# A change to a kernel

A Trainium2 kernel in raw Bass. Each change is traced through the code before it is run; then its result is given, and at the end why.

## The inputs

From the reference program:

~~~python
D_MODEL = 1024
BATCH = 1
SEQ = 1024
DEPTH = 1
DEC_BATCH = 8
DEC_SEQ = 4
PAST_LEN = 256
PAGE_SIZE = 128
HEAD_DIM = 64
N_HEADS = D_MODEL // HEAD_DIM
H_A = N_HEADS // 2
H_B = N_HEADS - H_A
KVH_B = 2
GROUP_B = H_B // KVH_B
IDX_HEADS = 8
IDX_DIM = 64
PATTERNS = ((128, 1), (512, 4), (2048, 16))
MAX_WINDOW = 2048
BAND = 128
TOPK_MAX = 256
QBLOCK = 128
ROPE_THETA = 500000.0
ROPE_DIM = HEAD_DIM // 4
D_FF = -(-8 * D_MODEL // (3 * 256)) * 256
EPS = 1e-6
PROJ_SIZES = (H_A * HEAD_DIM, H_A * HEAD_DIM, H_A * HEAD_DIM,
              H_B * HEAD_DIM, KVH_B * HEAD_DIM, KVH_B * HEAD_DIM,
              IDX_HEADS * IDX_DIM, IDX_DIM, IDX_HEADS)
PROJ_WIDTH = sum(PROJ_SIZES)
kernel_name = "hybrid_dilated_dsa_decoder_step"
_drawn_inputs = setup_inputs
def setup_inputs(seed: int = 0) -> dict:
    key = jax.random.key(seed)
    ks = jax.random.split(key, 24)
    f32 = jnp.float32
    n_pages = PAST_LEN // PAGE_SIZE
    n_pool = (5 * DEC_BATCH * n_pages + 3) // 4
    win_buf = min(MAX_WINDOW, PAST_LEN)
    nrm = lambda k, shape, scale=1.0: jax.random.normal(k, shape, f32) * scale
    gain = lambda k, shape: 1.0 + 0.02 * jax.random.normal(k, shape, f32)
    perm = jax.random.permutation(ks[8], n_pool)
    page_table = perm[:DEC_BATCH * n_pages].reshape(DEC_BATCH, n_pages).astype(jnp.int32)
    return {
        "x_prompt": nrm(ks[0], (BATCH, SEQ, D_MODEL)),
        "x_sample": nrm(ks[1], (DEC_BATCH, DEC_SEQ, D_MODEL)),
        "state_win_k": nrm(ks[2], (DEPTH, DEC_BATCH, win_buf, H_A, HEAD_DIM)),
        "state_win_v": nrm(ks[3], (DEPTH, DEC_BATCH, win_buf, H_A, HEAD_DIM)),
        "cache_k": nrm(ks[4], (DEPTH, n_pool, PAGE_SIZE, KVH_B, HEAD_DIM)),
        "cache_v": nrm(ks[5], (DEPTH, n_pool, PAGE_SIZE, KVH_B, HEAD_DIM)),
        "cache_idx_k": nrm(ks[6], (DEPTH, n_pool, PAGE_SIZE, IDX_DIM)),
        "page_table": page_table,
        "c_prompt": nrm(ks[7], (BATCH, D_MODEL)),
        "c_sample": nrm(ks[9], (DEC_BATCH, D_MODEL)),
        "w_ada": nrm(ks[10], (DEPTH, D_MODEL, 6 * D_MODEL), 0.5 * D_MODEL ** -0.5),
        "b_ada": nrm(ks[11], (DEPTH, 6 * D_MODEL), 0.02),
        "norm1_g": gain(ks[12], (DEPTH, D_MODEL)),
        "w_in": nrm(ks[13], (DEPTH, D_MODEL, PROJ_WIDTH), D_MODEL ** -0.5),
        "q_norm_a": gain(ks[14], (DEPTH, HEAD_DIM)),
        "k_norm_a": gain(ks[15], (DEPTH, HEAD_DIM)),
        "q_norm_b": gain(ks[16], (DEPTH, HEAD_DIM)),
        "k_norm_b": gain(ks[17], (DEPTH, HEAD_DIM)),
        "w_out": nrm(ks[18], (DEPTH, D_MODEL, D_MODEL), D_MODEL ** -0.5),
        "norm2_g": gain(ks[19], (DEPTH, D_MODEL)),
        "w_gate_up": nrm(ks[20], (DEPTH, D_MODEL, 2 * D_FF), D_MODEL ** -0.5),
        "w_down": nrm(ks[21], (DEPTH, D_FF, D_MODEL), D_FF ** -0.5),
    }
def setup_inputs(seed=0):
    import zlib
    import numpy as np
    out = dict(_drawn_inputs(seed))
    spreads = {}
    factors = {'norm1_g': 2.882,
     'q_norm_a': 8.0,
     'k_norm_a': 3.037,
     'q_norm_b': 8.0,
     'k_norm_b': 2.856,
     'norm2_g': 8.0}
    for name, (base, spread) in spreads.items():
        noise = np.random.default_rng([zlib.crc32(name.encode()), seed]).standard_normal(out[name].shape)
        drawn = base * np.exp(spread * noise) if base else spread * noise
        out[name] = __import__('jax').numpy.asarray(drawn.astype(out[name].dtype))
    for name, factor in factors.items():
        out[name] = (out[name] * factor).astype(out[name].dtype)
    return out
~~~

## The kernel

This version passes the check below. Parts that the changes do not touch are left out, as marked.

~~~python
from contextlib import ExitStack
import numpy as np
import concourse.bass as bass
from concourse import mybir
F32 = mybir.dt.float32
F32R = mybir.dt.float32r
BF16 = mybir.dt.bfloat16
U32 = mybir.dt.uint32
U8 = mybir.dt.uint8
I32 = mybir.dt.int32
ALU = mybir.AluOpType
ACT = mybir.ActivationFunctionType
AX = mybir.AxisListType
P = 128
D = 1024
KD = D // P
SEQ = 1024
# ... lines 18 to 20 left out
TOK = SEQ + NSAMP
THIRD = TOK // 3
NTILE = SEQ // P
HD = 64
PAST = 256
NEWW = PAST + NSAMP
DFF = 2816
NF = DFF // P
EPS = 1e-6
# ... lines 30 to 33 left out
IDXT = list(range(2, NTILE))
ROPE_H = 8
QA, KA, VA, QB, KB, VB, IQ, IK, IW, PROJ = 0, 512, 1024, 1536, 2048, 2176, 2304, 2816, 2880, 2888
PERS_END = 20480
# ... lines 38 to 95 left out
    def at(self, name, shape, dt, off):
        size = int(np.prod(shape[1:])) * {F32: 4, F32R: 4, BF16: 2, U32: 4, U8: 1, I32: 4}[dt]
        self.end = off + (size + 31) // 32 * 32
        assert self.end <= self.size, (name, self.end)
        return self.nc.alloc_sbuf_tensor_at(name, list(shape), dt, offset=self.base + off)
def build(nc, A):
    T = Tensors(nc)
    ctx = ExitStack()
    with ctx:
        def sem(name):
            return ctx.enter_context(nc.semaphore(name))
        bank = [ctx.enter_context(nc.psum_tensor(f"bank{b}", [P, 512], F32)) for b in range(4)]
        wide = [ctx.enter_context(nc.psum_tensor(f"wide{b}", [P, 1024], F32)) for b in range(2)]
        ident = T.at("ident", [P, P], F32, 0)
# ... lines 110 to 118 left out
        S = dict(T=T, sem=sem, bank=bank, wide=wide, ident=ident, causal=causal, ones=ones, modT=modT,
# ... lines 120 to 124 left out
def front(nc, A, S):
    T, sem, bank, wide = S["T"], S["sem"], S["bank"], S["wide"]
    ident, causal, ones, modT, vecT = S["ident"], S["causal"], S["ones"], S["modT"], S["vecT"]
# ... lines 128 to 326 left out
    with nc.Block() as block:
# ... lines 328 to 389 left out
        def _(pe):
# ... lines 391 to 408 left out
            for th in range(3):
                dst = wide[th // 2][:, 512 * (th % 2):512 * (th % 2) + THIRD]
# ... lines 411 to 431 left out
            def project(n):
# ... lines 433 to 437 left out
                for t in range(NTILE + 1):
# ... lines 439 to 445 left out
                    dst = bank[u % 2][:, 0:w]
# ... lines 447 to 451 left out
            def indexer():
# ... lines 453 to 466 left out
                for h in range(8):
# ... lines 468 to 477 left out
                    for a, i in enumerate(IDXT):
# ... lines 479 to 481 left out
                        L = (i + 1) * P
# ... lines 483 to 490 left out
            def sample_indexer(fill):
# ... lines 492 to 495 left out
                pe.transpose(bank[2][0:HD, 256:288], ikn[0:NSAMP, NTILE, :],
                             ident[0:NSAMP, 0:NSAMP]).then_inc(sx_tr, 1)
# ... lines 498 to 540 left out
        def _(act):
# ... lines 542 to 548 left out
            for t in range(NTILE + 1):
                rows = P if t < NTILE else NSAMP
                act.wait_ge(x_tr, 2 * t + 1)
                act.activation(xT[:, 0:4, t * P:t * P + rows],
                               bank[2][:].rearrange("p (k n) -> p k n", k=4)[:, :, 0:rows],
                               ACT.Copy).then_inc(x_lowT, 1)
# ... lines 555 to 559 left out
            for th in range(3):
                act.wait_ge(ssq_mm, (th + 1) * KD)
                act.activation(rstd[:, th * THIRD:(th + 1) * THIRD],
                               wide[th // 2][:, 512 * (th % 2):512 * (th % 2) + THIRD], ACT.Sqrt,
                               scale=1.0 / D, bias=EPS).then_inc(rstd_sd, 1)
            def ada_evac(a):
# ... lines 566 to 568 left out
                act.activation(modn[:, a % 2, :], bank[2][0:9, 0:WCH], ACT.Copy).then_inc(ada_nat, 1)
            def split_w(n):
# ... lines 571 to 580 left out
                act.activation(whi[:, c % 2, :, 0:w], raw[:, n % 3, :, 0:w], ACT.Copy).then_inc(whi_done, 1)
            def root(u):
                if u >= 0 and normed(u):
                    act.wait_ge(ss_ready, norm_before[u] + 1)
                    act.activation(sd[:, u % 4, 0:heads(u)], ss[:, u % 4, 0:heads(u)], ACT.Sqrt,
                                   scale=1.0 / HD, bias=EPS).then_inc(sd_ready, 1)
            def unit(u):
# ... lines 588 to 591 left out
                if kd == "iq":
                    act.activation(iqn[:, t, col - IQ:col - IQ + 256], src[:, 0:256], ACT.Copy).then_inc(unit_read, 1)
                elif kd == "ik":
                    act.activation(ikn[:, t, :], src[:, 0:HD], ACT.Copy)
                    act.activation(iw[:, t, :], src[:, HD:HD + 8], ACT.Copy,
                                   scale=float(8 ** -0.5 * HD ** -0.5)).then_inc(unit_read, 1)
# ... lines 598 to 609 left out
            for th in range(3):
                for k in range(KD):
                    act.wait_ge(xn_ready, th * KD + k + 1)
                    cols = slice(th * THIRD, (th + 1) * THIRD)
                    act.activation(xhi[:, k, cols], xnorm[:, k, cols], ACT.Copy).then_inc(xhi_done, 1)
# ... lines 615 to 626 left out
            act.activation(kk[:], ikn[:, 0:NTILE, :].unsqueeze(2).to_broadcast([P, NTILE, 2, HD]),
                           ACT.Copy).then_inc(ik_split, 1)
            def iq_high(h):
                if h >= 2:
                    act.wait_ge(tr_fill, 4 + 2 * (h - 1))
                act.activation(qst[:, h % 2, :, 0, :], iqn[:, 2:NTILE, h * HD:(h + 1) * HD],
                               ACT.Copy).then_inc(iq_hi, 1)
            iq_high(0)
            for keys in (ikH, ikL):
                for half in range(2):
                    fills += 1
                    act.wait_ge(tr_fill, fills)
                    act.activation(keys[:, half * 512:(half + 1) * 512], bank[2 + (fills - 1) % 2][:],
                                   ACT.Copy).then_inc(tr_out, 1)
            n = 0
            for h in range(8):
                if h + 1 < 8:
                    iq_high(h + 1)
                for part in range(2):
# ... lines 646 to 650 left out
                    act.activation(iqT[:, h % 2, part * 512:part * 512 + w], bank[2 + (fills - 1) % 2][:, 0:w],
                                   ACT.Copy).then_inc(tr_out, 1)
                for a, i in enumerate(IDXT):
# ... lines 654 to 656 left out
                    L = (i + 1) * P
                    act.activation(relu[:, n % 2, 0:L], wide[n % 2][:, 0:L], ACT.Relu).then_inc(ix_relu, 1)
# ... lines 659 to 679 left out
        def _(pool):
# ... lines 681 to 684 left out
            for th in range(3):
                for k in range(KD):
                    pool.wait_ge(xhi_done, th * KD + k + 1)
                    cols = slice(th * THIRD, (th + 1) * THIRD)
# ... lines 689 to 764 left out
        def _(v):
# ... lines 766 to 781 left out
            for th in range(3):
                cols = slice(th * THIRD, (th + 1) * THIRD)
                v.wait_ge(rstd_sd, th + 1)
                v.reciprocal(rstd[:, cols], rstd[:, cols]).then_inc(rstd_done, 1)
            for th in range(3):
                cols = slice(th * THIRD, (th + 1) * THIRD)
# ... lines 788 to 808 left out
            for th in range(3):
                cols = slice(th * THIRD, min((th + 1) * THIRD, SEQ))
                for k in range(KD):
                    v.tensor_scalar(xnorm[:, k, cols], xnorm[:, k, cols], sc1[:, k, 0:1], modT[:, k, 0:1],
                                    ALU.mult, ALU.add).then_inc(xn_ready, 1)
# ... lines 814 to 817 left out
            for h in range(8):
                for a, i in enumerate(IDXT):
                    L = (i + 1) * P
                    v.wait_ge(ix_relu, n + 1)
                    dst = sco[:, ioff[a]:ioff[a] + L]
                    if h == 0:
                        v.tensor_scalar(dst, relu[:, n % 2, 0:L], iw[:, i, h:h + 1], None,
                                        ALU.mult).then_inc(ix_acc, 1)
                    else:
                        v.wait_ge(ix_acc, n - 5)
                        v.scalar_tensor_tensor(out=dst, in0=relu[:, n % 2, 0:L], scalar=iw[:, i, h:h + 1], in1=dst,
                                               op0=ALU.mult, op1=ALU.add).then_inc(ix_acc, 1)
# ... lines 830 to 858 left out
            def causal_scores():
# ... lines 860 to 868 left out
                for a, r, o, w in tiles():
                    link(v.tensor_scalar(junk[0:r, o:o + w], sco[0:r, o:o + w], 0.0, 0.0, ALU.is_ge, ALU.add,
                                         accum_out=cnt[0:r, a:a + 1]))
            def orient():
# ... lines 873 to 875 left out
                link(v.tensor_scalar(sgn[:], flag[:], 2.0, -1.0, ALU.mult, ALU.add))
                link(v.tensor_tensor(kp[:], flag[:], tk[:, 1, :], ALU.mult))
                joined()
                link(v.tensor_tensor(kp[:], kp[:], tk[:, 2, :], ALU.add))
                for a, r, o, w in tiles():
                    link(v.tensor_scalar(sig[0:r, o:o + w], sco[0:r, o:o + w], sgn[0:r, a:a + 1], None, ALU.mult))
# ... lines 882 to 891 left out
            def count(b, group):
                if group == 0:
                    joined()
                for a, r, o, w in tiles():
                    if a in ((4, 5) if group == 0 else (0, 1, 2, 3, 6)):
                        link(v.tensor_scalar(junk[0:r, o:o + w], sig[0:r, o:o + w], cand[0:r, a:a + 1].bitcast(F32),
                                             0.0, ALU.is_ge, ALU.add, accum_out=cnt[0:r, a:a + 1]))
            def decide(b):
# ... lines 900 to 907 left out
                else:
                    link(v.tensor_tensor(flag[:], cand[:].bitcast(F32), sgn[:], ALU.mult))
            def select(a, r, o, w):
                joined()
                link(v.tensor_scalar(selG[0:r, 0:w], sco[0:r, o:o + w], flag[0:r, a:a + 1], 0.0, ALU.is_gt, ALU.add,
                                     accum_out=cnt[0:r, a:a + 1]))
# ... lines 914 to 919 left out
                link(v.scalar_tensor_tensor(out=sig[0:r, o:o + w], in0=sig[0:r, o:o + w], scalar=kp[0:r, a:a + 1],
                                            in1=selE[0:r, 0:w], op0=ALU.is_le, op1=ALU.mult))
# ... lines 922 to 925 left out
                dst = mask_sb[:] if a == 6 else mask_b[:, moff[IDXT[a]]:moff[IDXT[a]] + w]
                link(v.tensor_scalar(dst, sig[0:r, o:o + w], -NEG, None, ALU.mult))
# ... lines 928 to 933 left out
            def search(slot):
                while n_steps - len(steps) < -(-n_steps * (slot + 1) // n_slots):
                    steps.pop(0)()
# ... lines 937 to 943 left out
            def scale(u):
                if u >= NIDX and normed(u):
                    nh = heads(u)
                    v.wait_ge(sd_ready, norm_before[u] + 1)
                    v.reciprocal(rs[:, u % 4, 0:nh], sd[:, u % 4, 0:nh]).then_inc(rs_done, 1)
                    v.wait_ge(rs_done, norm_before[u] + 1)
                    for h in range(nh):
                        x = ubuf[:, u % 4, h * HD:(h + 1) * HD]
                        last = v.scalar_tensor_tensor(out=x, in0=x, scalar=rs[:, u % 4, h:h + 1],
                                                      in1=gains[:, GAIN[kind(u)], :], op0=ALU.mult, op1=ALU.mult)
                    last.then_inc(unit_norm, 1)
            for n in range(ada_at + 3, len(order)):
                if n in ada_no:
                    ada_bias(ada_no[n])
                else:
                    for t in range(NTILE + 1):
# ... lines 960 to 962 left out
                        scale(u - 1)
            scale(len(units) - 1)
            assert not steps
            joined()
def attention(nc, A, S):
    T, sem, bank, wide = S["T"], S["sem"], S["bank"], S["wide"]
    ident, mask_b, moff = S["ident"], S["mask_b"], S["moff"]
    oT = T.at("oT", [P, KD, TOK], F32, PERS_END)
    S["oT"] = oT
    qS = T.at("qS", [P, 2, SEQ], F32R, T.end)
    kH = T.at("kH", [P, 2, SEQ], F32R, T.end)
# ... lines 974 to 981 stand in the diff
    pL.append(T.at("pL1", [P, 8, 4, P], F32R, T.end))
    qn = T.at("qn", [P, 2, NTILE, P], F32, T.end)
    kn = T.at("kn", [P, 2, NTILE, P], F32, T.end)
    vn = T.at("vn", [P, 2, NTILE, P], F32, T.end)
    qst = T.at("qst2", [P, NTILE, 2, HD], F32R, T.end)
# ... lines 987 to 996 stand in the diff
        return h % 2 if mixer_a(h) else (h - 8) // 4
    def kbuild(h):
        return mixer_a(h) or h in (8, 12)
    def vbuild(h):
        return mixer_a(h) or h in (8, 9, 12, 13)
    def ksrc(h):
        if mixer_a(h):
            return (h // 2) % 2, slice(HD * (h % 2), HD * (h % 2) + HD)
        return 0, slice(HD * ((h - 8) // 4), HD * ((h - 8) // 4) + HD)
    kb_before = [sum(kbuild(g) for g in range(h)) for h in range(NH + 1)]
    vb_before = [sum(vbuild(g) for g in range(h)) for h in range(NH + 1)]
    last_k_user = {h: max(g for g in range(h) if kbuf(g) == kbuf(h)) for h in range(1, NH) if kbuild(h)
                   and any(kbuf(g) == kbuf(h) for g in range(h))}
    fills = []
    def setup_fills(h):
        r = [("q", h, 0), ("q", h, 1)]
        if kbuild(h):
            r += [("k", h, 0), ("k", h, 1), ("l", h, 0), ("l", h, 1)]
        return r
# ... lines 1016 to 1029 stand in the diff
    def by_act(f):
        return f[0] == "p" or f[2] == 0
    def by_dve(f):
        return f[0] == "p" or f[2] == 1
    act_before = [sum(by_act(f) for f in fills[:x]) for x in range(len(fills) + 1)]
# ... lines 1035 to 1040 stand in the diff
    q_hi = sem("q_hi")
    q_lo = sem("q_lo")
    k_hi = sem("k_hi")
    k_lo = sem("k_lo")
    v_hi = sem("v_hi")
    v_lo = sem("v_lo")
    zeroed = sem("zeroed")
    filled = sem("filled")
    act_out = sem("act_out")
    dve_out = sem("dve_out")
# ... lines 1051 to 1059 stand in the diff
        def _(sp):
            sp.dma_start(mask_a[:], A["mask_a"]).then_inc(mask_in, 16)
            for p in range(NH // 2):
                if p >= 2:
                    sp.wait_ge(q_lo, 2 * (p - 1))
                    if p <= 4:
                        sp.wait_ge(k_lo, 2 * (p - 1))
                        sp.wait_ge(v_lo, 2 * (p - 1))
                src = A["scr_q"][0:SEQ, p * P:(p + 1) * P].rearrange("(t p) c -> p t c", p=P)
                sp.dma_start(qn[:, p % 2], src).then_inc(q_in[p % 2], 16)
                if p < 4:
                    for dst, win in ((kn, A["win_k_p"]), (vn, A["win_v_p"])):
                        src = win[0, 0, :, 2 * p:2 * p + 2, :].rearrange("(t p) h d -> p t (h d)", p=P)
                        sp.dma_start(dst[:, p % 2], src).then_inc(kv_in[p % 2], 16)
                elif p == 4:
                    for dst, rows in ((kn, A["k_p"]), (vn, A["v_p"])):
                        src = rows[0, 0].rearrange("(t p) h d -> p t (h d)", p=P)
                        sp.dma_start(dst[:, 0], src).then_inc(kv_in[0], 16)
        def wait_q(e, h):
            p = h // 2
            e.wait_ge(q_in[p % 2], 16 * (p // 2 + 1))
        def wait_kv(e, h):
            p = min(h // 2, 4)
            e.wait_ge(kv_in[p % 2], 32 * (p // 2 + 1))
        @block.gpsimd
# ... lines 1085 to 1097 stand in the diff
                r, cols = ksrc(h)
                if kbuild(h):
                    pool.wait_ge(k_hi, kb_before[h] + 1)
                    pool.tensor_tensor(lst[:], kn[:, r, :, cols].unsqueeze(2).to_broadcast([P, NTILE, 2, HD]),
                                       kst[:].bitcast(F32), ALU.subtract).then_inc(k_lo, 1)
                if vbuild(h):
                    half = slice(0, HD) if h % 2 == 0 else slice(HD, P)
# ... lines 1105 to 1110 stand in the diff
                kind, a, b = fills[x]
                dst = bank[2 + x % 2]
                if x >= 2:
                    pe.wait_ge(act_out, act_before[x - 1])
                    pe.wait_ge(dve_out, dve_before[x - 1])
                if kind == "p":
                    i = a % NTILE
# ... lines 1118 to 1124 stand in the diff
                        pe.wait_ge(q_lo, a + 1)
                    else:
                        pe.wait_ge(k_lo, kb_before[a] + 1)
                    for j in range(4):
                        mm = pe.transpose(dst[:, j * P:(j + 1) * P],
                                          src[:, 4 * b + j].rearrange("p a d -> p (a d)").bitcast(F32), ident[:])
                mm.then_inc(filled, 1)
            def scores(n):
                h, i = divmod(n, NTILE)
                if i == 0:
                    last = head_fills[h][-1] + 1
                    pe.wait_ge(act_out, act_before[last])
                    pe.wait_ge(dve_out, dve_before[last])
                if n >= 2:
                    pe.wait_ge(s_max, n - 1)
                L = (i + 1) * P
                for c0 in range(0, L, 512):
                    c1 = min(c0 + 512, L)
                    for p, keys in enumerate((kH, kL)):
# ... lines 1144 to 1178 stand in the diff
                wait_q(act, h)
                if h >= 1:
                    act.wait_ge(filled, head_fills[h - 1][-1] + 1)
                act.activation(qst[:, :, 0, :], qn[:, (h // 2) % 2, :, HD * (h % 2):HD * (h % 2) + HD],
                               ACT.Copy).then_inc(q_hi, 1)
                if kbuild(h):
                    r, cols = ksrc(h)
                    wait_kv(act, h)
                    act.activation(kst[:], kn[:, r, :, cols].unsqueeze(2).to_broadcast([P, NTILE, 2, HD]),
                                   ACT.Copy).then_inc(k_hi, 1)
            def high_v(h):
                if vbuild(h):
                    half = slice(0, HD) if h % 2 == 0 else slice(HD, P)
                    r, cols = ksrc(h)
                    wait_kv(act, h)
                    if h >= 2:
                        act.wait_ge(o_mm, 2 * (h - 1))
                    act.activation(vH[:, h % 2, :, half], vn[:, r, :, cols], ACT.Copy).then_inc(v_hi, 1)
            def evac(x):
# ... lines 1198 to 1201 left out
                act.wait_ge(filled, x + 1)
                if kind == "p":
                    h, i = divmod(a, NTILE)
                    nb = min(4, i + 1 - 4 * b)
                    g = i // 4
                    if i % 4 == 0 and b == 0 and h >= 1:
                        act.wait_ge(o_mm, 2 * (h - 1) + g + 1)
                    act.activation(pH[g][:, 4 * b:4 * b + nb, i % 4, :],
                                   src[:, 0:nb * P].rearrange("p (j n) -> p j n", n=P), ACT.Copy).then_inc(act_out, 1)
                else:
                    stack_out(act, x)
            def stack_out(e, x):
                kind, h, half = fills[x]
                dst = {"q": qS, "k": kH, "l": kL}[kind]
                r = h % 2 if kind == "q" else kbuf(h)
                user = h - 2 if kind == "q" else last_k_user.get(h, -1)
                if user >= 0:
                    e.wait_ge(s_mm, NTILE * (user + 1))
                e.activation(dst[:, r, 512 * half:512 * half + 512], bank[2 + x % 2][:], ACT.Copy).then_inc(act_out, 1)
            act.wait_ge(zeroed, 1)
            high(0)
# ... lines 1223 to 1243 stand in the diff
                kind, a, b = fills[x]
                if not by_dve(fills[x]):
                    return
                src = bank[2 + x % 2]
                if kind == "p":
                    h, i = divmod(a, NTILE)
                    nb = min(4, i + 1 - 4 * b)
                    g = i // 4
                    v.wait_ge(act_out, act_before[x] + 1)
                    if i % 4 == 0 and b == 0 and h >= 1:
                        v.wait_ge(o_mm, 2 * (h - 1) + g + 1)
                    v.tensor_tensor(pL[g][:, 4 * b:4 * b + nb, i % 4, :],
                                    src[:, 0:nb * P].rearrange("p (j n) -> p j n", n=P),
                                    pH[g][:, 4 * b:4 * b + nb, i % 4, :].bitcast(F32),
                                    ALU.subtract).then_inc(dve_out, 1)
                else:
                    v.wait_ge(filled, x + 1)
                    dst = {"q": qS, "k": kH, "l": kL}[kind]
                    r = a % 2 if kind == "q" else kbuf(a)
                    user = a - 2 if kind == "q" else last_k_user.get(a, -1)
# ... lines 1264 to 1284 stand in the diff
                    if n >= 2:
                        v.wait_ge(s_exp, n - 1)
                    L = (i + 1) * P
# ... lines 1288 to 1297 stand in the diff
    KT = PAST // P
    qs = T.at("qs_s", [NSAMP, D], F32, PERS_END + 4 * KD * TOK)
    knew = T.at("knew", [NSAMP, 512 + P], F32, T.end)
    vnew = T.at("vnew", [NSAMP, 512 + P], F32, T.end)
    qa = T.at("qa_blk", [P, 4, NSEQ, 8, TSEQ], F32, T.end)
    qb = T.at("qb_blk", [P, NSEQ, 8, TSEQ], F32, T.end)
    kw = T.at("kw", [P, 3, KT, 512], F32, T.end)
# ... lines 1305 to 1313 left out
    smx = T.at("smx_s", [P, 4, NEWW], F32, T.end)
# ... lines 1315 to 1317 left out
    nmax = T.at("nmax_s", [P, 4], F32, T.end)
# ... lines 1319 to 1345 left out
    with nc.Block() as block:
        @block.sync
        def _(sp):
            sp.dma_start(pages[:], A["page_table"].rearrange("n p -> (n p)").unsqueeze(0)).then_inc(pg, 16)
            qb_cols = qs[:, 512:1024].rearrange("p (h a d) -> p h a d", h=4, a=2)
            loads = [(qs[:, 0:512], A["scr_q"][SEQ:TOK, 0:512])] + [
                (qb_cols[:, :, a, :], A["scr_q"][SEQ:TOK, 512 + 256 * a:768 + 256 * a]
# ... lines 1353 to 1361 left out
            for dst, src in loads:
                sp.dma_start(dst, src).then_inc(ld, 16)
# ... lines 1364 to 1373 left out
        def _(pool):
# ... lines 1375 to 1377 left out
            for n in range(NSEQ):
                for j in range(KT):
                    page = pool.value_load(pages[0:1, KT * n + j:KT * n + j + 1], min_val=0, max_val=n_pool - 1)
                    for dst, src in ((kpg, A["cache_k"]), (vpg, A["cache_v"])):
                        pool.dma_start(dst[:, n, j, :], src[0, bass.ds(page, 1)].rearrange("a p h d -> (a p) (h d)")
                                       ).then_inc(kv_pg, 16)
        @block.tensor
        def _(pe):
            pe.wait_ge(ld, NLOAD)
            for c in range(4):
                pe.transpose(bank[0][:, c * 32:c * 32 + 32], qs[:, c * P:(c + 1) * P], ident[0:NSAMP, 0:NSAMP])
            for c in range(4):
                mm = pe.transpose(bank[0][:, 128 + c * 32:160 + c * 32], qs[:, 512 + c * P:512 + (c + 1) * P],
                                  ident[0:NSAMP, 0:NSAMP])
            mm.then_inc(qt, 1)
            for c in range(5):
                mm = pe.transpose(bank[1][:, c * 32:c * 32 + 32], knew[:, c * P:(c + 1) * P], ident[0:NSAMP, 0:NSAMP])
# ... lines 1395 to 1432 left out
            for x in range(4):
                g = x % 2
                dst = wide[g][:, 0:512] if x < 2 else wide[g][:, 512:512 + P]
# ... lines 1436 to 1454 left out
        def _(act):
            for x in range(4):
                act.wait_ge(mx, x + 1)
                act.activation(pr[:, x, :], smx[:, x, :], ACT.Exp, scale=-1.0, bias=nmax[:, x:x + 1],
                               accum_out=lsum[:, x:x + 1]).then_inc(ex, 1)
        @block.vector
        def _(v):
            v.wait_ge(zero, 1)
            v.wait_ge(qt, 1)
            for h in range(8):
                c, half = h // 2, h % 2
                v.tensor_copy(qa[HD * half:HD * half + HD, c, :, h, :],
                              bank[0][HD * half:HD * half + HD, c * 32:c * 32 + 32].rearrange("p (n t) -> p n t", t=TSEQ))
            for h in range(8):
                c, half = h % 4, h // 4
                last = v.tensor_copy(qb[HD * half:HD * half + HD, :, h, :],
                                     bank[0][HD * half:HD * half + HD, 128 + c * 32:160 + c * 32]
                                     .rearrange("p (n t) -> p n t", t=TSEQ))
            last.then_inc(qe, 1)
            v.wait_ge(kt, 2)
            for r in range(2):
                v.tensor_copy(kTa[:, r, :, PAST:NEWW], bank[1][:, 0:128].rearrange("p (c n) -> p c n", c=4))
                last = v.tensor_copy(kTb[:, r, PAST:NEWW], bank[1][:, 128:160])
            last.then_inc(ke, 1)
# ... lines 1479 to 1492 left out
            for x in range(4):
                v.wait_ge(sc, NSEQ if x % 2 else NSEQ // 2)
                g, c0 = x % 2, 512 * (x // 2)
                v.tensor_tensor_reduce(smx[:, x, :], wide[g][:, c0:c0 + NEWW], mask[:, x, :], -(HD ** -0.5), 3e38,
                                       ALU.add, ALU.min, nmax[:, x:x + 1]).then_inc(mx, 1)
            for x in range(4):
                v.wait_ge(ex, x + 1)
                v.reciprocal(rsum[:, x:x + 1], lsum[:, x:x + 1]).then_inc(rc, 1)
                v.wait_ge(rc, x + 1)
                v.tensor_scalar(pr[:, x, :], pr[:, x, :], rsum[:, x:x + 1], None, ALU.mult).then_inc(nr, 1)
# ... lines 1503 to 1507 left out
            for x in range(4):
                g = x % 2
                v.wait_ge(om, x + 1)
                if x < 2:
                    src = wide[g][:, 0:512].rearrange("p (h d) -> p h d", d=HD)
                    v.tensor_tensor(ob[:, x, :].rearrange("p (h d) -> p h d", d=HD), src,
                                    headsel[:].unsqueeze(2).to_broadcast([P, 8, HD]), ALU.mult).then_inc(oe, 1)
                else:
                    src = wide[g][:, 512:640].rearrange("p (a d) -> p a d", a=2).unsqueeze(2).to_broadcast([P, 2, 4, HD])
                    v.tensor_tensor(ob[:, x, :].rearrange("p (a h d) -> p a h d", a=2, h=4), src,
                                    headsel[:].rearrange("p (a h) -> p a h", a=2).unsqueeze(3)
                                    .to_broadcast([P, 2, 4, HD]), ALU.mult).then_inc(oe, 1)
            v.wait_ge(xt, 1)
            v.tensor_copy(oT[:, :, SEQ:TOK], bank[3][:, 0:256].rearrange("p (k n) -> p k n", k=8)).then_inc(xe, 1)
def back(nc, A, S):
    T, sem, bank, wide = S["T"], S["sem"], S["bank"], S["wide"]
    ident, ones, modT, vecT, oT = S["ident"], S["ones"], S["modT"], S["vecT"], S["oT"]
# ... lines 1525 to 1592 left out
    with nc.Block() as block:
        @block.sync
        def _(sp):
# ... lines 1596 to 1619 left out
            for t in range(NTILE + 1):
# ... lines 1621 to 1623 left out
                dst = A["y_p"][0, t * P:(t + 1) * P, :] if t < NTILE else A["y_s"].rearrange("n t d -> (n t) d")
                sp.dma_start(dst, yn[0:rows, t % 3, :]).then_inc(y_out[t % 3], 16)
# ... lines 1626 to 1628 left out
        def _(pe):
# ... lines 1630 to 1664 left out
            def down(f, r, first):
# ... lines 1666 to 1668 left out
                for d in range(KD):
                    for th in range(3):
# ... lines 1671 to 1673 left out
                        dst = pb[4 + u % 4][:, 0:THIRD]
# ... lines 1675 to 1689 left out
            for t in range(NTILE + 1):
                rows = P if t < NTILE else NSAMP
                for half in range(2):
                    if t >= 2:
                        pe.wait_ge(y_ev2 if half else y_ev, t - 1)
# ... lines 1695 to 1699 left out
        def _(act):
            for k in range(KD):
                act.activation(ahi[:, k, :], oT[:, k, :], ACT.Copy).then_inc(o_hi, 1)
                if k == 0:
                    for d in range(2):
                        act.wait_ge(ow_in[d], 16)
                        act.activation(owh[:, d], ow[:, d], ACT.Copy).then_inc(ow_hi, 1)
            for d in range(2, KD):
                act.wait_ge(ow_in[d % 2], 16 * (d // 2 + 1))
                act.wait_ge(op_mm, 3 * (d - 1))
                act.activation(owh[:, d % 2], ow[:, d % 2], ACT.Copy).then_inc(ow_hi, 1)
# ... lines 1711 to 1717 left out
            for th in range(3):
                act.wait_ge(ssq, KD * (th + 1))
                act.activation(rstd[:, third(th)], pb[4 + th][:, 0:THIRD], ACT.Sqrt, scale=1.0 / D,
                               bias=EPS).then_inc(rs_a, 1)
            for th in range(3):
                for k in range(KD):
                    act.wait_ge(xn_b, th * KD + k + 1)
                    act.activation(ahi[:, k, third(th)], xn[:, k, third(th)], ACT.Copy).then_inc(xn_hi, 1)
            def split(f, r, fresh):
# ... lines 1727 to 1729 left out
                act.activation(gwh[:, r], gw[:, r], ACT.Copy).then_inc(gw_hi, 1)
# ... lines 1731 to 1733 left out
                act.activation(dwh[:, r, :], dw[:, r, :], ACT.Copy).then_inc(dw_hi, 1)
            def hidden(f, r, first):
                for th in range(3):
# ... lines 1737 to 1742 left out
                    act.activation(hhi[:, r, third(th)], hf[:, s, :], ACT.Copy).then_inc(h_hi, 1)
# ... lines 1744 to 1752 left out
            for t in range(NTILE + 1):
# ... lines 1754 to 1757 left out
                act.activation(yn[0:rows, t % 3, 0:512], pb[2 * (t % 2)][0:rows, :], ACT.Copy).then_inc(y_ev, 1)
        @block.gpsimd
        def _(pool):
            pool.memset(ysum[:], 0.0).then_inc(zero, 1)
            for k in range(KD):
                pool.wait_ge(o_hi, k + 1)
                pool.tensor_tensor(alo[:, k, :], oT[:, k, :], ahi[:, k, :].bitcast(F32), ALU.subtract).then_inc(o_lo, 1)
# ... lines 1765 to 1798 left out
        def _(v):
            v.scalar_tensor_tensor(out=sc2[:], in0=modT[:, 32:40, :], scalar=1.0,
                                   in1=vecT[:, 56:64].unsqueeze(2).to_broadcast([P, KD, 9]),
                                   op0=ALU.add, op1=ALU.mult).then_inc(op_link, 1)
            v.wait_ge(x_in, 16)
            for d in range(KD):
                for th in range(3):
# ... lines 1806 to 1808 left out
                    cols = slice(th * THIRD, th * THIRD + n)
# ... lines 1810 to 1812 left out
                    if th == 2:
                        v.tensor_tensor(otmp[:, d % 2, :].rearrange("p (n t) -> p n t", t=TSEQ),
                                        src[:, n:THIRD].rearrange("p (n t) -> p n t", t=TSEQ),
                                        modT[:, 16 + d, 1:9].unsqueeze(2).to_broadcast([P, NSEQ, TSEQ]),
                                        ALU.mult).then_inc(op_link, 1)
# ... lines 1818 to 1837 left out
            for th in range(3):
                cols = slice(th * THIRD, min((th + 1) * THIRD, SEQ))
# ... lines 1840 to 1851 left out
            def down(f, r, first):
                for d in range(KD):
                    for th in range(3):
                        u = 3 * d + th
                        n = min(THIRD, SEQ - th * THIRD)
                        cols = slice(th * THIRD, th * THIRD + n)
# ... lines 1858 to 1923 left out
~~~

## The check

Each version is built for the chip and then run in the instruction-level simulator with its race detector on. The run must end, and the outputs must be finite and agree with the reference within bounds. A version can fail by a data race, a semaphore race, a deadlock, NaN or inf, wrong values, a read of memory that it has not written, or a refusal by the build. The simulator fills memory that was never written with NaN and refuses most reads of bytes that still belong to an earlier tile.

## Change 1, to the kernel above

~~~diff
--- before.py
+++ after.py
@@ -974,8 +974,9 @@
     kL = T.at("kL", [P, 2, SEQ], F32R, T.end)
     vH = T.at("vH", [P, 2, NTILE, P], F32R, T.end)
     vL = T.at("vL", [P, 2, NTILE, P], F32R, T.end)
+    RING = 4
     smx = T.at("smx", [P, 2, SEQ], F32, T.end)
-    prob = T.at("prob", [P, 3, SEQ], F32, T.end)
+    prob = T.at("prob", [P, RING, SEQ], F32, T.end)
     pH = [T.at("pH0", [P, 4, 4, P], F32R, T.end)]
     pL = [T.at("pL0", [P, 4, 4, P], F32R, T.end)]
     pH.append(T.at("pH1", [P, 8, 4, P], F32R, T.end))
@@ -987,10 +988,13 @@
     kst = T.at("kst2", [P, NTILE, 2, HD], F32R, T.end)
     lst = T.at("lst2", [P, NTILE, 2, HD], F32R, T.end)
     mask_a = T.at("mask_a", [P, 1024], F32, T.end)
-    rl = T.at("rl", [P, 2, 512], F32, T.end)
     nmax = T.at("nmax", [P, 4], F32, T.end)
+    rowsum = T.at("rowsum", [P, 4], F32, T.end)
+    rinv = T.at("rinv", [P, 4], F32, T.end)
     NH = 16
     NSTEP = NH * NTILE
+    TURN = 3
+    LAST = NSTEP + TURN + 5
     def mixer_a(h):
         return h < 8
     def kbuf(h):
@@ -1016,14 +1020,14 @@
     at_step = {}
     for f in setup_fills(0):
         fills.append(f)
-    for n in range(NSTEP + 2):
+    for n in range(LAST):
         h, i = divmod(n, NTILE)
         at_step[n] = []
         if h + 1 < NH and 1 <= i <= 6 and i <= len(setup_fills(h + 1)):
             at_step[n].append(len(fills))
             fills.append(setup_fills(h + 1)[i - 1])
-        if n >= 2:
-            m = n - 2
+        if TURN <= n < NSTEP + TURN:
+            m = n - TURN
             for quad in range(m % NTILE // 4 + 1):
                 at_step[n].append(len(fills))
                 fills.append(("p", m, quad))
@@ -1035,6 +1039,11 @@
     dve_before = [sum(by_dve(f) for f in fills[:x]) for x in range(len(fills) + 1)]
     head_fills = {h: [x for x, f in enumerate(fills) if f[0] != "p" and f[1] == h] for h in range(NH)}
     step_fills = {m: [x for x, f in enumerate(fills) if f[0] == "p" and f[1] == m] for m in range(NSTEP)}
+    value_work = {n: [] for n in range(LAST)}
+    for k in range(2 * NH):
+        h, g = divmod(k, 2)
+        for s in range(4):
+            value_work[8 * h + 4 * g + 3 + TURN + 1 + s] = [(h, g, j) for j in range(s * (g + 1), (s + 1) * (g + 1))]
     mask_in = sem("mask_in")
     q_in = [sem(f"q_in{r}") for r in range(2)]
     kv_in = [sem(f"kv_in{r}") for r in range(2)]
@@ -1051,9 +1060,9 @@
     s_mm = sem("s_mm")
     s_max = sem("s_max")
     s_exp = sem("s_exp")
-    p_t = sem("p_t")
+    r_sum = sem("r_sum")
+    p_scaled = sem("p_scaled")
     o_mm = sem("o_mm")
-    o_l = sem("o_l")
     o_out = sem("o_out")
     with nc.Block() as block:
         @block.sync
@@ -1085,13 +1094,13 @@
         def _(pool):
             for par in range(2):
                 half = slice(HD, P) if par == 0 else slice(0, HD)
-                pool.memset(vH[:, par, :, half].bitcast(F32), 1.0)
+                pool.memset(vH[:, par, :, half].bitcast(F32), 0.0)
                 pool.memset(vL[:, par, :, half].bitcast(F32), 0.0)
             pool.memset(pH[0][:, 3, 2, :].bitcast(F32), 0.0)
             pool.memset(pL[0][:, 3, 2, :].bitcast(F32), 0.0)
             pool.memset(pH[1][:, 7, 2, :].bitcast(F32), 0.0)
             pool.memset(pL[1][:, 7, 2, :].bitcast(F32), 0.0).then_inc(zeroed, 1)
-            for h in range(NH):
+            def lows(h):
                 pool.wait_ge(q_hi, h + 1)
                 pool.tensor_tensor(qst[:, :, 1, :], qn[:, (h // 2) % 2, :, HD * (h % 2):HD * (h % 2) + HD],
                                    qst[:, :, 0, :].bitcast(F32), ALU.subtract).then_inc(q_lo, 1)
@@ -1105,6 +1114,15 @@
                     pool.wait_ge(v_hi, vb_before[h] + 1)
                     pool.tensor_tensor(vL[:, h % 2, :, half], vn[:, r, :, cols],
                                        vH[:, h % 2, :, half].bitcast(F32), ALU.subtract).then_inc(v_lo, 1)
+            lows(0)
+            for n in range(NSTEP):
+                h, i = divmod(n, NTILE)
+                L = (i + 1) * P
+                pool.wait_ge(r_sum, n + 1)
+                pool.tensor_scalar(prob[:, n % RING, 0:L], prob[:, n % RING, 0:L], rinv[:, n % 4:n % 4 + 1], None,
+                                   ALU.mult).then_inc(p_scaled, 1)
+                if i == 0 and h + 1 < NH:
+                    lows(h + 1)
         @block.tensor
         def _(pe):
             def fill(x):
@@ -1118,7 +1136,7 @@
                     last = min(4 * b + 4, i + 1)
                     for j in range(4 * b, last):
                         mm = pe.transpose(dst[:, (j - 4 * b) * P:(j - 4 * b + 1) * P],
-                                          prob[:, a % 3, j * P:(j + 1) * P], ident[:])
+                                          prob[:, a % RING, j * P:(j + 1) * P], ident[:])
                 else:
                     src = {"q": qst, "k": kst, "l": lst}[kind]
                     if kind == "q":
@@ -1144,35 +1162,39 @@
                         mm = pe.matmul(wide[n % 2][:, c0:c1], qS[:, h % 2, i * P:(i + 1) * P],
                                        keys[:, kbuf(h), c0:c1], start=(p == 0), stop=(p == 1))
                 mm.then_inc(s_mm, 1)
-            def values(m):
-                h, g = divmod(m // 4, 2)
-                last = step_fills[m][-1] + 1
-                pe.wait_ge(act_out, act_before[last])
-                pe.wait_ge(dve_out, dve_before[last])
-                pe.wait_ge(v_lo, vb_before[h + 1])
-                if h >= 1:
-                    pe.wait_ge(o_out, 2 * h + g - 1)
+            def values(h, g, j):
                 nj = 4 * g + 4
-                for j in range(nj):
-                    q0 = min(max(0, j - 4 * g), 2)
-                    dst = bank[g][:, q0 * P:512]
-                    for p, (a, b) in enumerate(((vH, pH), (vH, pL), (vL, pH))):
-                        mm = pe.matmul(dst, a[:, h % 2, j, :], b[g][:, j, q0:4, :].rearrange("p a b -> p (a b)"),
-                                       start=(j == 0 and p == 0), stop=(j == nj - 1 and p == 2))
-                mm.then_inc(o_mm, 1)
+                if j == 0:
+                    last = step_fills[NTILE * h + 4 * g + 3][-1] + 1
+                    pe.wait_ge(act_out, act_before[last])
+                    pe.wait_ge(dve_out, dve_before[last])
+                    pe.wait_ge(v_lo, vb_before[h + 1])
+                    if h >= 2 and h % 2 == 0:
+                        pe.wait_ge(o_out, h - 2 + g + 1)
+                q0 = min(max(0, j - 4 * g), 2)
+                dst = bank[g][:, q0 * P:512]
+                for p, (a, b) in enumerate(((vH, pH), (vH, pL), (vL, pH))):
+                    mm = pe.matmul(dst, a[:, h % 2, j, :], b[g][:, j, q0:4, :].rearrange("p a b -> p (a b)"),
+                                   start=(h % 2 == 0 and j == 0 and p == 0),
+                                   stop=(h % 2 == 1 and j == nj - 1 and p == 2))
+                if j == nj - 1:
+                    mm.then_inc(o_mm, 1)
             pe.wait_ge(zeroed, 1)
             for x in range(len(setup_fills(0))):
                 fill(x)
-            for n in range(NSTEP + 3):
+            for n in range(LAST):
                 if n < NSTEP:
                     scores(n)
-                for x in at_step.get(n, []):
+                todo = list(value_work[n])
+                for x in at_step[n]:
                     kind, a, _ = fills[x]
                     if kind == "p":
-                        pe.wait_ge(s_exp, a + 1)
+                        pe.wait_ge(p_scaled, a + 1)
                     fill(x)
-                if n >= 3 and (n - 3) % 4 == 3:
-                    values(n - 3)
+                    if todo:
+                        values(*todo.pop(0))
+                for w in todo:
+                    values(*w)
         @block.scalar
         def _(act):
             def high(h):
@@ -1223,21 +1245,27 @@
             high_v(0)
             for x in range(len(setup_fills(0))):
                 evac(x)
-            for n in range(NSTEP + 2):
+            for n in range(LAST):
                 h, i = divmod(n, NTILE)
-                if n < NSTEP:
-                    act.wait_ge(s_max, n + 1)
-                    if n >= 3:
-                        act.wait_ge(filled, step_fills[n - 3][-1] + 1)
-                    L = (i + 1) * P
-                    act.activation(prob[:, n % 3, 0:L], smx[:, n % 2, 0:L], ACT.Exp, scale=-1.0,
-                                   bias=nmax[:, n % 4:n % 4 + 1]).then_inc(s_exp, 1)
+                if 1 <= n <= NSTEP:
+                    m = n - 1
+                    act.wait_ge(s_max, m + 1)
+                    if m >= RING:
+                        act.wait_ge(filled, step_fills[m - RING][-1] + 1)
+                    L = (m % NTILE + 1) * P
+                    act.activation(prob[:, m % RING, 0:L], smx[:, m % 2, 0:L], ACT.Exp, scale=-1.0,
+                                   bias=nmax[:, m % 4:m % 4 + 1],
+                                   accum_out=rowsum[:, m % 4:m % 4 + 1]).then_inc(s_exp, 1)
                 if h + 1 < NH and i == 0:
                     high(h + 1)
                 for x in at_step[n]:
                     evac(x)
-                if h + 1 < NH and i == 4:
+                if h + 1 < NH and i == 7:
                     high_v(h + 1)
+                for h, g, j in value_work[n]:
+                    if h % 2 == 1 and j == 4 * g + 3:
+                        act.wait_ge(o_mm, 2 * h + g + 1)
+                        act.activation(oT[:, h // 2, 512 * g:512 * g + 512], bank[g][:], ACT.Copy).then_inc(o_out, 1)
         @block.vector
         def _(v):
             def evac(x):
@@ -1264,21 +1292,11 @@
                     if user >= 0:
                         v.wait_ge(s_mm, NTILE * (user + 1))
                     v.tensor_copy(dst[:, r, 512 * b:512 * b + 512], src[:]).then_inc(dve_out, 1)
-            def head_out(k):
-                h, g = divmod(k, 2)
-                o0, l0 = (0, HD) if h % 2 == 0 else (HD, 0)
-                v.wait_ge(o_mm, k + 1)
-                if k >= 2:
-                    v.wait_ge(o_out, k - 1)
-                v.reciprocal(rl[o0:o0 + HD, k % 2, :], bank[g][l0:l0 + HD, :]).then_inc(o_l, 1)
-                v.wait_ge(o_l, k + 1)
-                v.tensor_tensor(oT[o0:o0 + HD, h // 2, 512 * g:512 * g + 512], bank[g][o0:o0 + HD, :],
-                                rl[o0:o0 + HD, k % 2, :], ALU.mult).then_inc(o_out, 1)
             v.wait_ge(mask_in, 16)
             v.wait_ge(zeroed, 1)
             for x in range(len(setup_fills(0))):
                 evac(x)
-            for n in range(NSTEP + 5):
+            for n in range(LAST):
                 h, i = divmod(n, NTILE)
                 if n < NSTEP:
                     v.wait_ge(s_mm, n + 1)
@@ -1288,10 +1306,12 @@
                     mask = mask_a[:, 896 - P * i:1024] if mixer_a(h) else mask_b[:, moff[i]:moff[i] + L]
                     v.tensor_tensor_reduce(smx[:, n % 2, 0:L], wide[n % 2][:, 0:L], mask, -(HD ** -0.5), 3e38,
                                            ALU.add, ALU.min, nmax[:, n % 4:n % 4 + 1]).then_inc(s_max, 1)
-                for x in at_step.get(n, []):
+                if 1 <= n <= NSTEP:
+                    m = (n - 1) % 4
+                    v.wait_ge(s_exp, n)
+                    v.reciprocal(rinv[:, m:m + 1], rowsum[:, m:m + 1]).then_inc(r_sum, 1)
+                for x in at_step[n]:
                     evac(x)
-                if n >= 4 and (n - 4) % 4 == 3:
-                    head_out((n - 4) // 4)
 def sample_attention(nc, A, S):
     T, sem, bank, wide = S["T"], S["sem"], S["bank"], S["wide"]
     ident, mask_sb, oT = S["ident"], S["mask_sb"], S["oT"]
~~~

### Trace

1. Hunks in order.
 - Space: `RING = 4`, `prob` goes from 3 to 4 slots; `rl` goes; `rowsum` and `rinv` [P, 4] arrive; `TURN = 3`, `LAST = 136`.
 - Schedule: "p" fills move from step m+2 to m+3; `value_work` spreads the value matmuls over four steps per (h, g).
 - Semaphores: `p_t` and `o_l` go; `r_sum` and `p_scaled` arrive.
 - Pool: the other half of `vH` is set to 0.0 instead of 1.0; the body of the head loop becomes `lows(h)`; a loop over 128 steps scales `prob` in place by `rinv`, and calls `lows(h + 1)` at i == 0.
 - PE: transposes read `prob[:, a % RING]`; `values(h, g, j)` accumulates an even and an odd head into `bank[g]`; "p" fills wait on `p_scaled`.
 - ACT: Exp runs one step later with `accum_out=rowsum`; `high_v(h + 1)` moves from i == 4 to i == 7; ACT evacuates `bank[g]` into `oT`.
 - DVE: `head_out` goes; the reciprocal of `rowsum` into `rinv` arrives.

2. Space. From PERS_END 20480: `oT` 33792 gives 54272; `qS`, `kH`, `kL` 24576 give 78848; `vH`, `vL` 16384 give 95232; `smx` 8192 gives 103424; `prob` 16384 gives 119808; the four pH/pL tensors 49152 give 168960; `qn`, `kn`, `vn` 24576 give 193536; `qst`, `kst`, `lst` 12288 give 205824; `mask_a` 4096 gives 209920; `nmax`, `rowsum`, `rinv` 32 each give 210016. About 208 KiB, 212992 bytes, is usable per the Trainium skill's SBUF page. `self.size` is set in left-out lines, but the change adds only 64 bytes, since `rl`'s 4096 pays for the new slot. No fault is shown.

3. Operand legality. The Pool `tensor_scalar` reads and writes `prob` and reads `rinv`, all SBUF. No PSUM operand is given to Pool. ACT's evacuation reads PSUM `bank[g]` and writes fp32 `oT` in SBUF. Both are legal.

4. `value_work` keys are 8h + 4g + 7 + s. For (0,0) they are 7..10 with j = 0, 1, 2, 3; for (0,1) 11..14 with j pairs (0,1) to (6,7); for (15,1) 131..134, below 136. Every key lies in the dictionary. `values(h, g, 0)` at step 8h+4g+7 follows the last fill of its quad, issued at 8h+4g+6. This closes.

5. Accumulation across two heads. Does an odd head clear the even head's sum? `start` holds only for h even, j == 0, p == 0, and there q0 = 0, so the whole bank is covered; head 1 does not start. With the unused half of `vH` zero, head 0 adds nothing to partitions 64..127. `bank[0]` and `bank[1]` are separate, so neither start clears the other's bits. Sound.

6. Reuse of `pH[g]`. Head h+1 first writes it at step 8h+4g+11 after `o_mm` reaches 2h+g+1, incremented at step 8h+4g+10. Ordered.

7. The new chain for one step m is: DVE max (`s_max`), ACT Exp at step m+1 (`s_exp`), DVE reciprocal at step m+1 (`r_sum`), Pool scale (`p_scaled`), PE transpose at step m+3 (`filled`), ACT and DVE evacuation at step m+3. Pool is now inside the softmax chain, so every wait in Pool's stream needs a check against it.

8. Pool's stream: `lows(0)`; scale 0; `lows(1)`; scale 1; and so on. `lows(1)` waits `q_hi` >= 2, then `k_hi` >= 2, then, since `vbuild(1)` holds, `pool.wait_ge(v_hi, vb_before[h] + 1)`, which is `v_hi` >= 2.
 Who raises them? ACT's `high(1)` at step 0 gives `q_hi` = 2 and `k_hi` = 2. Its `filled` wait is on head 0's setup fills, which are issued before the loop. `high_v(0)` gave `v_hi` = 1. The second increment is in `high_v(1)`, called on ACT at `i == 7`, step 7.

9. Can ACT reach step 7 while Pool waits there?
 - Step 0: `high(1)` runs.
 - Steps 1 to 2: Exp of 0 and 1, plus evacuation of head 1's q fills (the first by ACT, the second by DVE). Those fills need `q_lo` >= 2, which `lows(1)` raises before its v part. They pass.
 - Step 3: Exp of 2; a k fill, for which `k_lo` = 2 is raised before the v part; then the "p" fill of m = 0, which needs `p_scaled` >= 1. Pool scaled 0 before entering `lows(1)`. It passes.
 - Step 4: Exp of 3, which has no ring wait since 3 < 4. Then `at_step[4]` holds the other k fill and ("p", 1, 0).

10. The "p" fill of m = 1 on PE: `pe.wait_ge(p_scaled, a + 1)` is `p_scaled` >= 2. That count comes from Pool's scale of n = 1, which follows `lows(1)` on the same queue. Pool stands at `v_hi` >= 2. ACT's `evac(x)` for this fill executes `act.wait_ge(filled, x + 1)`, and `filled` comes only from the PE transpose that is blocked. ACT is therefore held at step 4, before `high_v(1)` at step 7.
 The cycle is Pool on `v_hi`, ACT on `filled`, PE on `p_scaled`, Pool.

11. Is there another source for any of them? `v_hi` is incremented only in `high_v`; `p_scaled` only in Pool's scale; `filled` only by PE's fills, in order. The waits sit in one engine's stream each, and the Trainium skill's PSUM page gives strict FIFO queues for ScalarE and GpSimdE. No timing releases the cycle.

12. Could something fail before step 4? DVE reads `rowsum` after `s_exp`; Pool reads `rinv` after `r_sum`; the first `rinv` slot reuse (m = 4, DVE step 5) is not reached, since DVE's step-4 evacuation waits on `act_out` behind the same fill. `smx[n % 2]` is rewritten only after `s_exp` >= n - 1. The in-place `prob[0]` scale follows Exp 0, and its transpose follows the scale. No race or unwritten read occurs in those steps.

13. Forecast. The space and operand checks close, and the accumulation scheme is coherent. The cycle in steps 8 to 11 is certain on every schedule and is met in head 0, ahead of any value matmul. The run should hang.

Verdict before the run: it deadlocks (chance of passing: 3 in 100).

### Result

The version deadlocked.

~~~text
DeadlockException: Deadlock detected!
simulate(): machine quiescent with 19 timeline(s) still parked — deadlock:
  core 0 I-10871: parked on SemWait { wait: SyncWait { sync_type: semaphore, id: 174, ant_name: Some("filled"), wait_mode: sem_ge_imm, wait_value: Some(12), wait_reg: None }, receive_overhead_ns: 8 }
  core 0 I-11906: parked on SemWait { wait: SyncWait { sync_type: semaphore, id: 175, ant_name: Some("act_out"), wait_mode: sem_ge_imm, wait_value: Some(7), wait_reg: None }, receive_overhead_ns: 7 }
  core 0 I-7590: parked on SemWait { wait: SyncWait { sync_type: semaphore, id: 172, ant_name: Some("v_lo"), wait_mode: sem_ge_imm, wait_value: Some(2), wait_reg: None }, receive_overhead_ns: 0 }
  core 0 I-7634: parked on SemWait { wait: SyncWait { sync_type: semaphore, id: 171, ant_name: Some("v_hi"), wait_mode: sem_ge_imm, wait_value: Some(2), wait_reg: None }, receive_overhead_ns: 35 }
[cut]
~~~

## Trying a fix

Step 10 found this cycle. Pool is parked at `v_hi` 2, ACT at `filled` 12 (the m = 1 fill), DVE at `act_out` 7 and SP at `v_lo` 2; the message is cut. `high_v` must stay at `i == 7`, so Pool's v part moves later.

~~~diff
--- before.py
+++ after.py
@@ -1110,5 +1110,7 @@
                     pool.tensor_tensor(lst[:], kn[:, r, :, cols].unsqueeze(2).to_broadcast([P, NTILE, 2, HD]),
                                        kst[:].bitcast(F32), ALU.subtract).then_inc(k_lo, 1)
+            def low_v(h):
                 if vbuild(h):
+                    r, cols = ksrc(h)
                     half = slice(0, HD) if h % 2 == 0 else slice(HD, P)
                     pool.wait_ge(v_hi, vb_before[h] + 1)
@@ -1116,4 +1118,5 @@
                                        vH[:, h % 2, :, half].bitcast(F32), ALU.subtract).then_inc(v_lo, 1)
             lows(0)
+            low_v(0)
             for n in range(NSTEP):
                 h, i = divmod(n, NTILE)
@@ -1124,4 +1127,6 @@
                 if i == 0 and h + 1 < NH:
                     lows(h + 1)
+                if i == 7 and h + 1 < NH:
+                    low_v(h + 1)
         @block.tensor
         def _(pe):
~~~

Pool now scales step 8h+7 before it waits for `v_hi`, while ACT needs only scales through 8h+4 to reach `high_v(h + 1)`. PE first needs the new `v_lo` at step 8h+15, and SP's reload for heads 4 and 5 needs it well before step 24. No count or space changes. The remaining risk is a fault hidden behind the deadlock: the in-place scaling, the two-head accumulation, or the limit in `self.size`. Chance of passing: 86 in 100.

The patched version passed the check.

The run confirms that the deadlock is gone and that the outputs agree; the patched version was not run on a chip. The patch cures the fault, keeps the whole change and adds no wait. It gives up the V part's place right after the K part. The plan's "`high_v` must stay at `i == 7`" is too strong: `i == 4` fails, since `o_mm` >= 2h comes at PE's step 8h+6, whose first fill can wait for ACT's evacuation of step 8h+5, but `i == 6` is reachable too.

## Why change 1 failed

The rule comes from the code: a wait in an engine's stream can end only if its producer is reachable without anything queued behind that wait. The Trainium skill's PSUM page gives ACT and Pool strict FIFO queues, so a chip would hang too (not run). Before the change the "p" fills waited on ACT's `s_exp`, and Pool was outside the softmax chain, so its wait for V held up no transpose of `prob`.

The trace in hindsight. The forecast was right, and steps 8 to 11 decided it. Step 2 left a doubt over `self.size`, set in left-out lines; the program reached the simulator, which settles the space doubt. The accumulation scheme of step 5 and the `pH[g]` reuse of step 6 lie after the hang and were not exercised by the first run; the patched version keeps both unchanged and passes in the simulator.

To carry over. When a change puts an engine into a per-step chain, list every other wait in that engine's program order, and check that each one's producer can be reached without the steps queued behind it; above all when the same change also moves a producer later.
